# Two-layer trunk: gated LRU and mLSTM attention, then chunked state-space layer

A Trainium2 kernel in Tile, and a series of changes to it. Each change is traced through the code, then its result is given.

The kernel keeps the residual `acc` and its norm-weighted hi/lo float32r halves `xh` and `xl` in SBUF, each as 16 blocks of 128 features by 512 positions. `proj` streams weights through `load_w`, which splits each chunk into `hi` and `lo`, and `mm3` accumulates three TensorE products per 128-row block into one PSUM bank. The first layer projects four heads, spills q, k, v and gate rows to DRAM, then runs `lru_tile` while `attention` advances as a generator stepped by `tick()`. The second layer loops over eight groups, with `bcgen`, `pair`, `late` and the `fin` of each `ztile` as generators around the `xbc` projections, and the final projection and normalisation follow in two halves. Pools `L0`, `A`, `B` and `L1` share SBUF over time, and dependency tracking on tiles generates every semaphore and slot wait.

## The inputs

The reference program's inputs, by name, type and shape:

~~~text
x: float32 [1, 512, 2048]
e_norm: float32 [1, 2048]
e_w_in: float32 [1, 2048, 8192]
e_conv_l_w: float32 [1, 4, 2048]
e_conv_l_b: float32 [1, 2048]
e_lru_wa: float32 [1, 16, 128, 128]
e_lru_ba: float32 [1, 2048]
e_lru_wx: float32 [1, 16, 128, 128]
e_lru_bx: float32 [1, 2048]
e_lru_lam: float32 [1, 2048]
e_conv_m_w: float32 [1, 4, 2048]
e_conv_m_b: float32 [1, 2048]
e_w_q: float32 [1, 4, 512, 256]
e_w_k: float32 [1, 4, 512, 256]
e_w_v: float32 [1, 4, 512, 512]
e_w_o: float32 [1, 4, 512, 512]
e_w_if: float32 [1, 4096, 8]
e_b_if: float32 [1, 8]
e_m_norm: float32 [1, 4, 512]
e_w_out: float32 [1, 4096, 2048]
o_norm: float32 [1, 2048]
o_w_in: float32 [1, 2048, 10304]
o_conv_w: float32 [1, 4, 6144]
o_conv_b: float32 [1, 6144]
o_dt_bias: float32 [1, 64]
o_a_log: float32 [1, 64]
o_d_skip: float32 [1, 64]
o_gnorm: float32 [1, 4096]
o_w_out: float32 [1, 4096, 2048]
final_norm: float32 [2048]
~~~

## The kernel

This version passes the check below.

~~~python
from contextlib import ExitStack
import numpy as np
import concourse.bass as bass
import concourse.tile as tile
from concourse import mybir
from concourse._compat import with_exitstack
F32 = mybir.dt.float32
F32R = mybir.dt.float32r
AF = mybir.ActivationFunctionType
ALU = mybir.AluOpType
PSUM = bass.MemoryType.PSUM
DRAM = bass.MemoryType.DRAM
P = 128
S = 512
D = 2048
KD = D // P
EPS = 1e-6
NH = 4
NG = 8
_W = [
    ("e_norm", 16),
    ("ident", 128), ("mask", 128), ("ones", 128), ("gsel", 36), ("o_norm", 16), ("f_norm", 16),
    ("cl_w", 64), ("cl_b", 16), ("ba", 16), ("bx", 16), ("lam", 16),
    ("cm_w", 64), ("cm_b", 16), ("m_norm", 16), ("b_i", 1), ("b_f", 1),
    ("oc_w", 192), ("oc_b", 48), ("dskip", 32), ("gnorm", 32),
    ("dt_b", 1), ("a_log", 1),
]
OFF = {}
_o = 0
for _n, _c in _W:
    OFF[_n] = (_o, _c)
    _o += _c
NPAR = _o
@with_exitstack
def trunk(ctx, tc, x_t, par, w_in0, w_qkvo, w_lru, w_if, w_out0, w_in1, w_out1, out):
    nc = tc.nc
    v, sc, gp, pe = nc.vector, nc.scalar, nc.gpsimd, nc.tensor
    MUL, ADD, SUB, MAX, MIN = ALU.mult, ALU.add, ALU.subtract, ALU.max, ALU.min
    cst = ctx.enter_context(tc.tile_pool(name="cst", bufs=1))
    wp = ctx.enter_context(tc.tile_pool(name="wp", bufs=3))
    pmm = ctx.enter_context(tc.tile_pool(name="pmm", bufs=3, space=PSUM))
    pax = ctx.enter_context(tc.tile_pool(name="pax", bufs=4, space=PSUM))
    pon = ctx.enter_context(tc.tile_pool(name="pon", bufs=1, space=PSUM))
    dr = ctx.enter_context(tc.tile_pool(name="dr", bufs=1, space=DRAM))
    def dma(o, i):
        return nc.sync.dma_start(o, i)
    prm = cst.tile([P, NPAR], F32, name="prm")
    def pc(name, j=0, n=1):
        o = OFF[name][0] + j
        return prm[:, o:o + n]
    ident = pc("ident", 0, 128)
    mask = pc("mask", 0, 128)
    ones = pc("ones", 0, 128)
    eps = cst.tile([P, 1], F32, name="eps")
    v.memset(eps, EPS)
    r_bc = cst.tile([P, S], F32, name="r_bc")
    acc_t = cst.tile([P, KD, S], F32, name="acc")
    acc = [acc_t[:, k] for k in range(KD)]
    xh = [cst.tile([P, S], F32R, name=f"xh{k}") for k in range(KD)]
    xl = [cst.tile([P, S], F32R, name=f"xl{k}") for k in range(KD)]
    xpairs = list(zip(xh, xl))
    raws = [cst.tile([P, S + 3], F32, name=f"raw{i}") for i in range(2)]
    for t in raws:
        v.memset(t[:, 0:3], 0.0)
    raw_i = [0]
    def next_raw():
        raw_i[0] += 1
        return raws[raw_i[0] % len(raws)]
    gens = []
    def spawn(g):
        gens.append([0, g])
        step(gens[-1])
    def step(e):
        try:
            e[0] = next(e[1])
        except StopIteration:
            gens.remove(e)
    def tick():
        for e in list(gens):
            e[0] -= 1
            if e[0] <= 0:
                step(e)
    def drain():
        while gens:
            tick()
    def load_w(src, n=512, dst=None):
        with tc.high_priority(offset=3000):
            raw = wp.tile([P, 512], F32, tag="wraw", name="wraw")
            if dst is None:
                hi = wp.tile([P, 512], F32R, tag="whi", name="whi", bufs=4)
                lo = wp.tile([P, 512], F32R, tag="wlo", name="wlo", bufs=4)
            else:
                hi, lo = dst
            nc.sync.dma_start(raw[:, :n], src)
            sc.copy(hi[:, :n], raw[:, :n])
            v.tensor_tensor(lo[:, :n], raw[:, :n], hi[:, :n].bitcast(F32), op=SUB)
        return hi, lo
    def mm3(ps, w, mov, first, last):
        (wh, wl), (mh, ml) = w, mov
        pe.matmul(ps, wh, mh, start=first, stop=False)
        pe.matmul(ps, wh, ml, start=False, stop=False)
        pe.matmul(ps, wl, mh, start=False, stop=last)
    def proj(ps, chunks, mov):
        n = len(mov)
        i = 0
        for c, src in enumerate(chunks):
            hi, lo = load_w(src)
            for kk in range(4):
                ks = slice(kk * P, (kk + 1) * P)
                mm3(ps, (hi[:, ks], lo[:, ks]), mov[i], i == 0, i == n - 1)
                i += 1
            if c < len(chunks) - 1:
                tick()
    def split(hi, lo, src):
        sc.copy(hi, src)
        v.tensor_tensor(lo, src, hi.bitcast(F32), op=SUB)
    def mmt(name="mm"):
        return pmm.tile([P, S], F32, tag="mm", name=name)
    def axt(name="ax"):
        return pax.tile([P, S], F32, tag="ax", name=name)
    def recip(dst, src, w=S):
        for o in range(0, w, P):
            v.reciprocal(dst[:, o:o + P], src[:, o:o + P])
    def rstd(dst, ssqs, n, tmp, w=S):
        ps = axt("rs")
        for i, q in enumerate(ssqs):
            pe.matmul(ps[:, :w], ones, q, start=(i == 0), stop=(i == len(ssqs) - 1))
        sc.activation(tmp, ps[:, :w], AF.Sqrt, bias=eps, scale=1.0 / n)
        recip(dst, tmp, w)
    def log1p(dst, e, t1, t2):
        v.tensor_scalar(t1, e, 2.0, None, op0=ADD)
        v.reciprocal(t1, t1)
        v.tensor_tensor(t1, e, t1, op=MUL)
        v.tensor_tensor(t2, t1, t1, op=MUL)
        v.tensor_scalar(dst, t2, 1.0 / 15, 1.0 / 13, op0=MUL, op1=ADD)
        for c in (11, 9, 7, 5, 3, 1):
            v.tensor_tensor(dst, dst, t2, op=MUL)
            v.tensor_scalar(dst, dst, 1.0 / c, None, op0=ADD)
        v.scalar_tensor_tensor(dst, t1, 2.0, dst, op0=MUL, op1=MUL)
    def softplus(dst, x, s, t0, t1, t2):
        v.scalar_tensor_tensor(t0, x, -1.0, x, op0=MUL, op1=MAX)
        sc.activation(t0, t0, AF.Exp, scale=-1.0)
        log1p(dst, t0, t1, t2)
        v.tensor_scalar(t0, x, s, 0.0, op0=MUL, op1=MAX)
        v.tensor_tensor(dst, dst, t0, op=ADD)
    def conv(dst, raw, w, b):
        sc.activation(dst, raw[:, 3:3 + S], AF.Identity, bias=b, scale=w[:, 3:4])
        for i in range(3):
            v.scalar_tensor_tensor(dst, raw[:, i:i + S], w[:, i:i + 1], dst, op0=MUL, op1=ADD)
    def prenorm(k, norm):
        sc.mul(xh[k], acc[k], pc(norm, k))
        v.scalar_tensor_tensor(xl[k], acc[k], pc(norm, k), xh[k].bitcast(F32), op0=MUL, op1=SUB)
    def sumsq(src, first, ssq, sq, eng=gp):
        if first:
            sc.activation(ssq, src, AF.Square)
        else:
            sc.activation(sq, src, AF.Square)
            eng.tensor_tensor(ssq, ssq, sq, op=ADD)
    def outproj(w_out, g, ys, js, done=None):
        for j in js:
            ps = mmt("po")
            proj(ps, [w_out[j, g]], ys)
            v.tensor_tensor(acc[j], acc[j], ps, op=ADD)
            if done is not None:
                done(j)
            tick()
    def cols(w, j):
        return [w[j, c] for c in range(4)]
    qd = [dr.tile([2, P, S], F32, name=f"qd{h}") for h in range(NH)]
    kd = [dr.tile([2, P, S], F32, name=f"kd{h}") for h in range(NH)]
    vd = [dr.tile([P, 4, S], F32, name=f"vd{h}") for h in range(NH)]
    od = [dr.tile([4, P, S], F32, name=f"od{h}") for h in range(NH)]
    md = dr.tile([2 * NH, S], F32, name="md")
    pL0 = tc.tile_pool(name="L0", bufs=1)
    L0 = pL0.__enter__()
    sp = [L0, 7]
    def st(name="s"):
        return sp[0].tile([P, S], F32, tag="s", name=name, bufs=sp[1])
    nlam = L0.tile([P, 16], F32, name="nlam")
    aiT = L0.tile([P, 16], F32, name="aiT")
    ln = [L0.tile([P, 16], F32, name=f"ln{i}") for i in range(3)]
    n0 = OFF["ident"][0]
    dma(prm[:, :n0], par[:, :n0])
    dma(acc_t[:, 0:1], x_t[:, 0:1])
    dma(acc_t[:, 1:2], x_t[:, 1:2])
    for k in range(2, KD, 2):
        dma(acc_t[:, k:k + 2], x_t[:, k:k + 2])
        if k == 4:
            dma(prm[:, n0:], par[:, n0:])
    for k in range(KD):
        prenorm(k, "e_norm")
    ssq0 = [st("ssq0"), st("ssq0b")]
    for k in range(KD):
        sumsq(acc[k], k < 2, ssq0[k % 2], None if k < 2 else st("sq"), gp if k % 2 else v)
    def yslot(name):
        return (L0.tile([P, S], F32R, tag="yh", name=name + "h", bufs=8),
                L0.tile([P, S], F32R, tag="yl", name=name + "l", bufs=8))
    pA = tc.tile_pool(name="A", bufs=1)
    PA = pA.__enter__()
    wif = PA.tile([P, 32, 8], F32, name="wif")
    dma(wif, w_if)
    ps_g = pon.tile([P, S], F32, tag="on", name="ps_g")
    v.memset(ps_g, 0.0)
    gcount = [0]
    def gate_mm(kt, rhs):
        for i in range(4):
            pe.matmul(ps_g[32 * i:32 * i + 8, :], wif[:, kt[i]], rhs[i],
                      start=(gcount[0] == 0), stop=(gcount[0] == 7), tile_position=(0, 32 * i))
        gcount[0] += 1
    for h in range(NH):
        xm, xc = [], []
        for t in range(4):
            j = 4 * h + t
            ps = mmt("xm")
            proj(ps, cols(w_in0, 16 + j), xpairs)
            if j == 0:
                rstd(r_bc, ssq0, D, st("std"))
            raw = next_raw()
            v.tensor_tensor(raw[:, 3:], ps, r_bc, op=MUL)
            m = yslot("xm")
            split(m[0], m[1], raw[:, 3:])
            xm.append(m)
            a = st("ca")
            conv(a, raw, pc("cm_w", 4 * j, 4), pc("cm_b", j))
            s = st("cs")
            sc.activation(s, a, AF.Sigmoid)
            v.tensor_tensor(a, a, s, op=MUL)
            c = yslot("xc")
            split(c[0], c[1], a)
            xc.append(c)
            tick()
            if j == 0:
                softplus(nlam, pc("lam", 0, 16), -1.0, *ln)
                v.tensor_scalar(nlam, nlam, -8.0, None, op0=MUL)
        zm = []
        for t in range(4):
            j = 4 * h + t
            ps = mmt("zm")
            proj(ps, cols(w_in0, 48 + j), xpairs)
            z = PA.tile([P, S], F32, tag="zm", name="zm", bufs=4)
            v.tensor_tensor(z, ps, r_bc, op=MUL)
            s = st("zs")
            sc.activation(s, z, AF.Sigmoid)
            v.scalar_tensor_tensor(z, z, pc("m_norm", j), s, op0=MUL, op1=MUL)
            zm.append(z)
            tick()
        def vgen(vt, h, t):
            yield 1
            pt = axt("vtr")
            for s in range(4):
                pe.transpose(pt[:, s * P:(s + 1) * P], vt[:, s * P:(s + 1) * P], ident)
            vn = PA.tile([P, 4, P], F32, tag="vn", name="vn", bufs=2)
            sc.copy(vn.rearrange("p a b -> p (a b)"), pt)
            dma(vd[h][:, :, t * P:(t + 1) * P], vn)
        def ggen(kt, rhs):
            yield 2
            gate_mm(kt, rhs)
        vts = []
        for t in range(4):
            ps = mmt("v")
            proj(ps, [w_qkvo[h, 4 + t]], xm)
            vt = PA.tile([P, S], F32, tag="vt", name="vt", bufs=5)
            sc.copy(vt, ps)
            vts.append(vt)
            spawn(vgen(vt, h, t))
            tick()
        spawn(ggen([16 + 4 * h + t for t in range(4)], vts))
        for t in range(4):
            ps = mmt("o")
            proj(ps, [w_qkvo[h, 8 + t]], xm)
            s = st("os")
            sc.activation(s, ps, AF.Sigmoid)
            v.tensor_tensor(zm[t], zm[t], s, op=MUL)
            dma(od[h][t], zm[t])
            tick()
        qk = []
        for t in range(4):
            ps = mmt("qk")
            proj(ps, [w_qkvo[h, t]], xc)
            q = PA.tile([P, S], F32, tag="qk", name="qk", bufs=4)
            if t < 2:
                sc.copy(q, ps)
                dma(qd[h][t], q)
            else:
                sc.activation(q, ps, AF.Copy, scale=1.0 / 16)
                dma(kd[h][t - 2], q)
            qk.append(q)
            tick()
        spawn(ggen([2 * h, 2 * h + 1, 8 + 2 * h, 9 + 2 * h], qk))
    def gates():
        yield 4
        g_s = st("gs")
        sc.copy(g_s, ps_g)
        yield 1
        pg = axt("pg")
        pe.matmul(pg[0:36], pc("gsel", 0, 36), g_s, start=True, stop=True)
        g_i, g_f, g_t0, g_t1, g_t2 = [st(f"g{i}")[0:4] for i in range(5)]
        g_G = st("gG")[0:4]
        v.tensor_scalar(g_i, pg[0:4], pc("b_i")[0:4], None, op0=ADD)
        sc.copy(g_f, pg[32:36])
        v.tensor_scalar(g_f, g_f, pc("b_f")[0:4], None, op0=ADD)
        softplus(g_G, g_f, -1.0, g_t0, g_t1, g_t2)
        for c in range(4):
            cs = slice(c * P, (c + 1) * P)
            v.tensor_tensor_scan(g_t0[:, cs], ones[0:4], g_G[:, cs],
                                 0.0 if c == 0 else g_t0[:, c * P - 1:c * P], op0=MUL, op1=ADD)
        v.tensor_tensor(g_i, g_i, g_t0, op=ADD)
        v.tensor_tensor_scan(g_t1, g_i, g_i, 0.0, op0=MAX, op1=MAX)
        v.tensor_tensor(g_t2, g_t0, g_t1, op=SUB)
        sc.activation(g_t2, g_t2, AF.Exp)
        dma(md[0:NH], g_t1)
        dma(md[NH:2 * NH], g_t2)
        yield 4
        pt = axt("aitr")
        for s in range(4):
            pe.transpose(pt[:, 4 * s:4 * s + 4], g_i[:, s * P:(s + 1) * P], ident[0:4, 0:4])
        sc.copy(aiT, pt[:, 0:16])
    def lru_tile(j, out_y):
        ps = mmt("xl")
        proj(ps, cols(w_in0, j), xpairs)
        raw = next_raw()
        v.tensor_tensor(raw[:, 3:], ps, r_bc, op=MUL)
        xc = PB.tile([P, S], F32, tag="xc", name="xc", bufs=2)
        conv(xc, raw, pc("cl_w", 4 * j, 4), pc("cl_b", j))
        ch = PB.tile([P, S], F32R, tag="ch", name="ch", bufs=1)
        cl = PB.tile([P, S], F32R, tag="cl", name="cl", bufs=1)
        split(ch, cl, xc)
        tick()
        psz = mmt("zl")
        proj(psz, cols(w_in0, 32 + j), xpairs)
        z = PB.tile([P, S], F32, tag="z", name="z", bufs=1)
        v.tensor_tensor(z, psz, r_bc, op=MUL)
        wh, wl = load_w(w_lru[j], 256)
        pr, pi = axt("pr"), axt("pi")
        for b, pg in ((0, pr), (1, pi)):
            ws = slice(b * P, (b + 1) * P)
            mm3(pg, (wh[:, ws], wl[:, ws]), (ch, cl), True, True)
        r = st("r")
        i = st("i")
        s = st("zs")
        sc.activation(r, pr, AF.Sigmoid, bias=pc("ba", j))
        sc.activation(i, pi, AF.Sigmoid, bias=pc("bx", j))
        sc.activation(s, z, AF.Sigmoid)
        v.tensor_tensor(z, z, s, op=MUL)
        v.tensor_tensor(i, i, xc, op=MUL)
        v.tensor_scalar(r, r, nlam[:, j:j + 1], None, op0=MUL)
        a = st("a")
        sc.activation(a, r, AF.Exp)
        sc.activation(r, r, AF.Tanh, scale=-1.0)
        a2 = st("a2")
        sc.activation(a2, a, AF.Square)
        v.scalar_tensor_tensor(r, a2, 1.0, r, op0=ADD, op1=MUL)
        sc.activation(r, r, AF.Sqrt)
        v.tensor_tensor(i, i, r, op=MUL)
        v.tensor_tensor_scan(r, a, i, 0.0, op0=MUL, op1=ADD)
        v.tensor_tensor(r, r, z, op=MUL)
        y = yslot("yl")
        split(y[0], y[1], r)
        out_y.append(y)
        tick()
    def attention(h, out_y):
        def at(name):
            return PB.tile([P, S], F32, tag="at", name=name, bufs=6)
        q = [at("q") for _ in range(2)]
        k = [at("k") for _ in range(2)]
        for t in range(2):
            dma(q[t], qd[h][t])
            dma(k[t], kd[h][t])
        M, em = at("M"), at("em")
        dma(M, md[h].partition_broadcast(P))
        dma(em, md[NH + h].partition_broadcast(P))
        yield 2
        pt = []
        for j in range(4):
            n = S - j * P
            p = PB.tile([P, n], F32, tag=f"P{j}", name="Pt", bufs=1)
            v.tensor_scalar(p, M[:, j * P:], aiT[:, 4 * j + h:4 * j + h + 1], 0.0, op0=SUB, op1=MAX)
            sc.activation(p, p, AF.Exp, scale=-1.0)
            gp.tensor_tensor(p[:, :P], p[:, :P], mask, op=MUL)
            pt.append(p)
        yield 1
        for j in range(4):
            n = S - j * P
            ps = axt("S")
            for t in range(2):
                pe.matmul(ps[:, :n], k[t][:, j * P:(j + 1) * P], q[t][:, j * P:],
                          start=(t == 0), stop=(t == 1))
            v.tensor_tensor(pt[j], pt[j], ps[:, :n], op=MUL)
            if j == 1:
                yield 1
        psum = st("psum")
        sc.copy(psum, pt[0])
        for j in range(1, 4):
            gp.tensor_tensor(psum[:, j * P:], psum[:, j * P:], pt[j], op=ADD)
        yield 2
        hs = []
        for t in range(4):
            pn = axt("num")
            V = PB.tile([P, 4, P], F32, tag="V", name="V", bufs=2)
            dma(V, vd[h][:, :, t * P:(t + 1) * P])
            for j in range(4):
                pe.matmul(pn[:, j * P:], V[:, j], pt[j], start=(j == 0), stop=(j == 3))
            if t == 0:
                pd = axt("den")
                pe.matmul(pd, ones, psum, start=True, stop=True)
                ad = st("ad")
                sc.activation(ad, pd, AF.Abs)
                v.tensor_tensor(em, em, ad, op=MAX)
                recip(em, em)
                ssq = st("ssq")
            hh = at("h")
            v.tensor_tensor(hh, pn, em, op=MUL)
            hs.append(hh)
            sumsq(hh, t == 0, ssq, None if t == 0 else st("sq"))
            yield 1
        yield 2
        rstd(ssq, [ssq], S, st("std"))
        for t in range(4):
            og = PB.tile([P, S], F32, tag="og", name="og", bufs=1)
            dma(og, od[h][t])
            v.tensor_tensor(og, og, ssq, op=MUL)
            v.tensor_tensor(hs[t], hs[t], og, op=MUL)
            y = yslot("ym")
            split(y[0], y[1], hs[t])
            out_y.append(y)
    spawn(gates())
    first = True
    for g in range(4):
        yl, ym = [], []
        for t in range(4):
            if first:
                ps0 = None
                drain_gates = True
                first = False
                pB = None
                PB = None
                while gens:
                    tick()
                pA.__exit__(None, None, None)
                pB = tc.tile_pool(name="B", bufs=1)
                PB = pB.__enter__()
            lru_tile(4 * g + t, yl)
            if t == 0:
                spawn(attention(g, ym))
        drain()
        ssq1 = st("ssq1") if g == 3 else None
        def last(j):
            prenorm(j, "o_norm")
            sumsq(acc[j], j == 0, ssq1, None if j == 0 else st("sq"))
        outproj(w_out0, 4 + g, ym, range(KD))
        outproj(w_out0, g, yl, range(KD), done=last if g == 3 else None)
    std1 = st("std")
    pL1 = None
    dad = dr.tile([64, S], F32, name="dad")
    ed = dr.tile([64, S], F32, name="ed")
    dcd = dr.tile([64, 2], F32, name="dcd")
    ps = mmt("dt")
    proj(ps, cols(w_in1, 80), xpairs)
    rstd(r_bc, [ssq1], D, std1)
    pB.__exit__(None, None, None)
    pL0.__exit__(None, None, None)
    L1 = ctx.enter_context(tc.tile_pool(name="L1", bufs=1))
    sp[0], sp[1] = L1, 6
    def lt(tag, bufs=1, shape=(P, S), dt=F32):
        return L1.tile(list(shape), dt, tag=tag, name=tag, bufs=bufs)
    dasT, dtT, dwT = [lt(n, shape=(P, 4, 64)) for n in ("dasT", "dtT", "dwT")]
    dcb = lt("dcb", shape=(P, 64, 2))
    na = lt("na", shape=(P, 1))[0:64]
    dc = lt("dc", shape=(P, 2))[0:64]
    def dtgen():
        d0 = st("d0")[0:64]
        dt = st("dt")[0:64]
        t0, t1, t2 = st("t0")[0:64], st("t1")[0:64], st("t2")[0:64]
        v.tensor_tensor(d0, ps[0:64], r_bc[0:64], op=MUL)
        v.tensor_scalar(d0, d0, pc("dt_b")[0:64], None, op0=ADD)
        softplus(dt, d0, 1.0, t0, t1, t2)
        sc.activation(na, pc("a_log")[0:64], AF.Exp)
        v.tensor_scalar(na, na, -1.0, None, op0=MUL)
        v.tensor_scalar(t0, dt, na, None, op0=MUL)
        for c in range(4):
            cs = slice(c * P, (c + 1) * P)
            v.tensor_tensor_scan(d0[:, cs], ones[0:64], t0[:, cs], 0.0, op0=MUL, op1=ADD)
            sc.activation(t1[:, cs], d0[:, cs], AF.Exp, scale=-1.0, bias=d0[:, (c + 1) * P - 1:(c + 1) * P])
        dma(dad, d0)
        sc.activation(t2, d0, AF.Exp)
        dma(ed, t2)
        v.tensor_copy(dc, t2.rearrange("p (c l) -> p c l", l=P)[:, 1:3, P - 1])
        dma(dcd, dc)
        dma(dcb.rearrange("p a b -> p (a b)"), dcd.rearrange("a b -> (a b)").partition_broadcast(P))
        v.tensor_tensor(t1, t1, dt, op=MUL)
        yield 8
        for src, dst in ((d0, dasT), (dt, dtT), (t1, dwT)):
            pt = axt("dtr")
            for c in range(4):
                pe.transpose(pt[:, c * 64:(c + 1) * 64], src[:, c * P:(c + 1) * P], ident[0:64, 0:64])
            sc.copy(dst.rearrange("p a b -> p (a b)"), pt[:, 0:256])
    def yslot1(name):
        return lt("yh", 6, dt=F32R), lt("yl", 6, dt=F32R)
    def xbc(j, dst):
        ps = mmt("xbc")
        proj(ps, cols(w_in1, 32 + j), xpairs)
        raw = next_raw()
        v.tensor_tensor(raw[:, 3:], ps, r_bc, op=MUL)
        conv(dst, raw, pc("oc_w", 4 * j, 4), pc("oc_b", j))
        s = st("xs")
        sc.activation(s, dst, AF.Sigmoid)
        v.tensor_tensor(dst, dst, s, op=MUL)
    def bcgen(G):
        Bt, Ct = G["Bt"], G["Ct"]
        CB, Bn = lt("CB", shape=(P, 4, P)), lt("Bn", shape=(P, 3 * P))
        G["CB"], G["Bn"] = CB, Bn
        yield 3
        ps = axt("CB")
        for c in range(4):
            cs = slice(c * P, (c + 1) * P)
            pe.matmul(ps[:, cs], Bt[:, cs], Ct[:, cs], start=True, stop=True)
        v.tensor_tensor(CB, ps.rearrange("p (c l) -> p c l", l=P),
                        mask.unsqueeze(1).to_broadcast([P, 4, P]), op=MUL)
        ps = axt("Btr")
        for c in range(3):
            cs = slice(c * P, (c + 1) * P)
            pe.transpose(ps[:, cs], Bt[:, cs], ident)
        sc.copy(Bn, ps[:, :3 * P])
    def pair(G, t, xs):
        Ct, CB, Bn = G["Ct"], G["CB"], G["Bn"]
        j = 4 * G["g"] + t
        h0 = 2 * j
        pts = []
        dabs = []
        for e in range(2):
            dab = lt("dab", 2)
            dma(dab, dad[h0 + e].partition_broadcast(P))
            dabs.append(dab)
        E = lt("E", 1)
        dma(E[0:64], ed[h0].partition_broadcast(64))
        dma(E[64:128], ed[h0 + 1].partition_broadcast(64))
        yield 3
        ps = axt("xtr")
        for c in range(4):
            cs = slice(c * P, (c + 1) * P)
            pe.transpose(ps[:, cs], xs[:, cs], ident)
        p4 = ps.rearrange("p (c h d) -> p c h d", h=2, d=64)
        xdt = lt("xdt", 2, (P, 4, P))
        xw = lt("xw", 2, (P, 3, P))
        v.tensor_tensor(xw.rearrange("p c (h d) -> p c h d", d=64), p4[:, 0:3],
                        dwT[:, 0:3, h0:h0 + 2].unsqueeze(3).to_broadcast([P, 3, 2, 64]), op=MUL)
        v.tensor_tensor(xdt.rearrange("p c (h d) -> p c h d", d=64), p4,
                        dtT[:, :, h0:h0 + 2].unsqueeze(3).to_broadcast([P, 4, 2, 64]), op=MUL)
        for e in range(2):
            pt = lt("Pt", 2, (P, 4, P))
            for c in range(4):
                v.tensor_scalar(pt[:, c], dabs[e][:, c * P:(c + 1) * P], dasT[:, c, h0 + e:h0 + e + 1], 0.0,
                                op0=SUB, op1=MIN)
            sc.activation(pt, pt, AF.Exp)
            v.tensor_tensor(pt, pt, CB, op=MUL)
            pts.append(pt)
        yield 2
        pst = axt("st")
        for c in range(3):
            cs = slice(c * P, (c + 1) * P)
            pe.matmul(pst[:, cs], Bn[:, cs], xw[:, c], start=True, stop=True)
        Sx = lt("Sx", 1, (P, 3, P))
        sc.copy(Sx[:, 0], pst[:, 0:P])
        for c in (1, 2):
            v.tensor_tensor(Sx[:, c].rearrange("p (h d) -> p h d", d=64),
                            Sx[:, c - 1].rearrange("p (h d) -> p h d", d=64),
                            dcb[:, h0:h0 + 2, c - 1].unsqueeze(2).to_broadcast([P, 2, 64]), op=MUL)
            v.tensor_tensor(Sx[:, c], Sx[:, c], pst[:, c * P:(c + 1) * P], op=ADD)
        pd = axt("yd")
        for c in range(4):
            for e in range(2):
                pe.matmul(pd[e * 64:(e + 1) * 64, c * P:(c + 1) * P], xdt[:, c, e * 64:(e + 1) * 64],
                          pts[e][:, c], start=True, stop=True)
        v.scalar_tensor_tensor(xs, xs, pc("dskip", j), pd, op0=MUL, op1=ADD)
        yield 1
        po = axt("yo")
        for c in range(1, 4):
            cs = slice(c * P, (c + 1) * P)
            pe.matmul(po[:, cs], Sx[:, c - 1], Ct[:, cs], start=True, stop=True)
        v.tensor_tensor(E[:, P:], E[:, P:], po[:, P:], op=MUL)
        v.tensor_tensor(xs[:, P:], xs[:, P:], E[:, P:], op=ADD)
        G["y"][t] = xs
    def ztile(G, t):
        j = 4 * G["g"] + t
        ps = mmt("z")
        proj(ps, cols(w_in1, j), xpairs)
        z = lt("z", 1)
        v.tensor_tensor(z, ps, r_bc, op=MUL)
        s = st("zs")
        sc.activation(s, z, AF.Sigmoid)
        v.tensor_tensor(z, z, s, op=MUL)
        def fin():
            while G["y"][t] is None:
                yield 1
            y = G["y"][t]
            v.tensor_tensor(y, y, z, op=MUL)
            if t == 0:
                G["ssq"] = lt("ssq")
            sumsq(y, t == 0, G["ssq"], None if t == 0 else st("sq"))
            G["n"] += 1
        spawn(fin())
    def late(G):
        while G["n"] < 4:
            yield 1
        yield 2
        ssq = G["ssq"]
        rstd(ssq, [ssq], S, st("std"))
        for t in range(4):
            y = G["y"][t]
            v.scalar_tensor_tensor(y, y, pc("gnorm", 4 * G["g"] + t), ssq, op0=MUL, op1=MUL)
            p = yslot1("y")
            split(p[0], p[1], y)
            G["out"].append(p)
    spawn(dtgen())
    prev = None
    for g in range(NG):
        G = dict(g=g, y=[None] * 4, n=0, out=[])
        G["Bt"], G["Ct"] = lt("Bt"), lt("Ct")
        xbc(32 + g, G["Bt"])
        tick()
        xbc(40 + g, G["Ct"])
        spawn(bcgen(G))
        tick()
        def q(lo, hi):
            if prev is not None:
                assert len(prev["out"]) == 4
                outproj(w_out1, prev["g"], prev["out"], range(lo, hi))
        for t in range(4):
            xs = lt("xs", 5)
            xbc(4 * g + t, xs)
            spawn(pair(G, t, xs))
            tick()
            if t == 1:
                q(0, 5)
        for t in range(4):
            ztile(G, t)
            tick()
            if t == 1:
                q(5, 10)
        spawn(late(G))
        q(10, 16)
        prev = G
    drain()
    wl = [load_w(w_out1[j, NG - 1], dst=(xh[j], xl[j])) for j in range(KD)]
    H = S // 2
    for hf in range(2):
        hs = slice(hf * H, (hf + 1) * H)
        ssq = st("ssq2")[:, :H]
        for j in range(KD):
            pst = mmt("po")
            for kk in range(4):
                ks = slice(kk * P, (kk + 1) * P)
                y = prev["out"][kk]
                mm3(pst[:, :H], (wl[j][0][:, ks], wl[j][1][:, ks]), (y[0][:, hs], y[1][:, hs]), kk == 0, kk == 3)
            a = acc[j][:, hs]
            v.tensor_tensor(a, a, pst[:, :H], op=ADD)
            sumsq(a, j == 0, ssq, None if j == 0 else st("sq")[:, :H])
            if j % 4 == 3:
                sc.mul(a, a, pc("f_norm", j))
        r = r_bc[:, hs]
        rstd(r, [ssq], D, st("std")[:, :H], H)
        for j in range(KD):
            a = acc[j][:, hs]
            if j % 4 == 3:
                gp.tensor_tensor(a, a, r, op=MUL)
            else:
                v.scalar_tensor_tensor(a, a, pc("f_norm", j), r, op0=MUL, op1=MUL)
            if j % 4 == 3:
                dma(out[hf, :, j - 3:j + 1], acc_t[:, j - 3:j + 1, hs])
def _cm(vec):
    return np.ascontiguousarray(vec.reshape(-1, P).T)
def _wpack(w, nch):
    k, n = w.shape
    return np.ascontiguousarray(
        w.reshape(nch, 4, P, n // P, P).transpose(3, 0, 2, 1, 4)).reshape(n // P, nch, P, 4 * P)
def _taps(w):
    t, c = w.shape
    return np.ascontiguousarray(w.reshape(t, c // P, P).transpose(2, 1, 0)).reshape(P, -1)
def _col(vec, at=0):
    o = np.zeros((P, 1), np.float32)
    o[at:at + vec.shape[0], 0] = vec
    return o
def _pack(i):
    i = {k: np.asarray(a) for k, a in i.items()}
    gsel = np.zeros((P, 36), np.float32)
    for b in range(4):
        for c in range(2 * NH):
            gsel[32 * b + c, c if c < NH else 32 + c - NH] = 1.0
    par = {
        "ident": np.eye(P, dtype=np.float32),
        "mask": np.triu(np.ones((P, P), np.float32)),
        "ones": np.ones((P, P), np.float32),
        "gsel": gsel,
        "e_norm": _cm(i["e_norm"][0]), "o_norm": _cm(i["o_norm"][0]), "f_norm": _cm(i["final_norm"]),
        "cl_w": _taps(i["e_conv_l_w"][0]), "cl_b": _cm(i["e_conv_l_b"][0]),
        "ba": _cm(i["e_lru_ba"][0]), "bx": _cm(i["e_lru_bx"][0]), "lam": _cm(i["e_lru_lam"][0]),
        "cm_w": _taps(i["e_conv_m_w"][0]), "cm_b": _cm(i["e_conv_m_b"][0]),
        "m_norm": _cm(i["e_m_norm"][0].reshape(-1)),
        "b_i": _col(i["e_b_if"][0, :NH]), "b_f": _col(i["e_b_if"][0, NH:]),
        "oc_w": _taps(i["o_conv_w"][0]), "oc_b": _cm(i["o_conv_b"][0]),
        "dskip": _cm(np.repeat(i["o_d_skip"][0], 64)), "gnorm": _cm(i["o_gnorm"][0]),
        "dt_b": _col(i["o_dt_bias"][0]), "a_log": _col(i["o_a_log"][0]),
    }
    par = np.concatenate([par[n] for n, _ in _W], axis=1)
    w_if = i["e_w_if"][0].reshape(32, P, 2 * NH).transpose(1, 0, 2)
    qkvo = np.stack([
        np.concatenate([_wpack(i[n][0, h], 1)[:, 0] for n in ("e_w_q", "e_w_k", "e_w_v", "e_w_o")])
        for h in range(NH)])
    w1 = i["o_w_in"][0]
    w1 = np.concatenate([w1, np.zeros((D, 64), np.float32)], axis=1)
    return {
        "x_t": np.ascontiguousarray(i["x"][0].T.reshape(KD, P, S).transpose(1, 0, 2)),
        "par": np.ascontiguousarray(par),
        "w_in0": _wpack(i["e_w_in"][0], 4),
        "w_qkvo": np.ascontiguousarray(qkvo),
        "w_lru": np.concatenate([i["e_lru_wa"][0], i["e_lru_wx"][0]], axis=2),
        "w_if": np.ascontiguousarray(w_if),
        "w_out0": _wpack(i["e_w_out"][0], 8),
        "w_in1": _wpack(w1, 4),
        "w_out1": _wpack(i["o_w_out"][0], 8),
    }
def kernel(**inputs):
    import concourse.bacc as bacc
    from concourse.bass_utils import run_bass_kernel_spmd
    packed = _pack(inputs)
    nc = bacc.Bacc("TRN2", target_bir_lowering=False, num_devices=1)
    arrays, args = {}, []
    for name, a in packed.items():
        arrays[f"in_{name}_dram"] = a
        args.append(nc.dram_tensor(f"in_{name}_dram", a.shape, F32, kind="ExternalInput").ap())
    args.append(nc.dram_tensor("out_0_dram", (2, P, KD, S // 2), F32, kind="ExternalOutput").ap())
    with tile.TileContext(nc) as tc:
        trunk(tc, *args)
    r = run_bass_kernel_spmd(nc, [arrays], core_ids=[0])
    o = r.results[0]["out_0_dram"]
    return np.ascontiguousarray(o.transpose(0, 3, 2, 1)).reshape(1, S, D)
~~~

## The check

Each version is built for the chip and then run in the instruction-level simulator with its race detector on. The run must end, and the outputs must be finite and agree with the reference within bounds. A version can fail by a data race (a PSUM bank conflict among them), a semaphore race, a deadlock, NaN or inf, wrong values, a read of memory that it has not written, or a refusal by the build. The simulator fills memory that was never written with NaN and refuses most reads of bytes that still belong to an earlier tile. Tile gives a tile its slot at its first write; tiles of one tag take their slots in the order in which the code first writes them, while other ready work may be reordered; a deadlock over slots is found when the kernel is built.

## Change 1, to the kernel above

~~~diff
--- before.py
+++ after.py
@@ -87,8 +87,8 @@
         with tc.high_priority(offset=3000):
             raw = wp.tile([P, 512], F32, tag="wraw", name="wraw")
             if dst is None:
-                hi = wp.tile([P, 512], F32R, tag="whi", name="whi", bufs=4)
-                lo = wp.tile([P, 512], F32R, tag="wlo", name="wlo", bufs=4)
+                hi = wp.tile([P, 512], F32R, tag="whi", name="whi")
+                lo = wp.tile([P, 512], F32R, tag="wlo", name="wlo")
             else:
                 hi, lo = dst
             nc.sync.dma_start(raw[:, :n], src)
@@ -118,15 +118,12 @@
         return pmm.tile([P, S], F32, tag="mm", name=name)
     def axt(name="ax"):
         return pax.tile([P, S], F32, tag="ax", name=name)
-    def recip(dst, src, w=S):
-        for o in range(0, w, P):
-            v.reciprocal(dst[:, o:o + P], src[:, o:o + P])
     def rstd(dst, ssqs, n, tmp, w=S):
         ps = axt("rs")
         for i, q in enumerate(ssqs):
             pe.matmul(ps[:, :w], ones, q, start=(i == 0), stop=(i == len(ssqs) - 1))
         sc.activation(tmp, ps[:, :w], AF.Sqrt, bias=eps, scale=1.0 / n)
-        recip(dst, tmp, w)
+        v.reciprocal(dst, tmp)
     def log1p(dst, e, t1, t2):
         v.tensor_scalar(t1, e, 2.0, None, op0=ADD)
         v.reciprocal(t1, t1)
@@ -200,7 +197,6 @@
     wif = PA.tile([P, 32, 8], F32, name="wif")
     dma(wif, w_if)
     ps_g = pon.tile([P, S], F32, tag="on", name="ps_g")
-    v.memset(ps_g, 0.0)
     gcount = [0]
     def gate_mm(kt, rhs):
         for i in range(4):
@@ -328,7 +324,7 @@
         tick()
         psz = mmt("zl")
         proj(psz, cols(w_in0, 32 + j), xpairs)
-        z = PB.tile([P, S], F32, tag="z", name="z", bufs=1)
+        z = PB.tile([P, S], F32, tag="z", name="z", bufs=2)
         v.tensor_tensor(z, psz, r_bc, op=MUL)
         wh, wl = load_w(w_lru[j], 256)
         pr, pi = axt("pr"), axt("pi")
@@ -406,7 +402,7 @@
                 ad = st("ad")
                 sc.activation(ad, pd, AF.Abs)
                 v.tensor_tensor(em, em, ad, op=MAX)
-                recip(em, em)
+                v.reciprocal(em, em)
                 ssq = st("ssq")
             hh = at("h")
             v.tensor_tensor(hh, pn, em, op=MUL)
@@ -416,7 +412,7 @@
         yield 2
         rstd(ssq, [ssq], S, st("std"))
         for t in range(4):
-            og = PB.tile([P, S], F32, tag="og", name="og", bufs=1)
+            og = PB.tile([P, S], F32, tag="og", name="og", bufs=2)
             dma(og, od[h][t])
             v.tensor_tensor(og, og, ssq, op=MUL)
             v.tensor_tensor(hs[t], hs[t], og, op=MUL)
@@ -453,7 +449,7 @@
     pL1 = None
     dad = dr.tile([64, S], F32, name="dad")
     ed = dr.tile([64, S], F32, name="ed")
-    dcd = dr.tile([64, 2], F32, name="dcd")
+    dcd = dr.tile([64, 4], F32, name="dcd")
     ps = mmt("dt")
     proj(ps, cols(w_in1, 80), xpairs)
     rstd(r_bc, [ssq1], D, std1)
@@ -464,9 +460,9 @@
     def lt(tag, bufs=1, shape=(P, S), dt=F32):
         return L1.tile(list(shape), dt, tag=tag, name=tag, bufs=bufs)
     dasT, dtT, dwT = [lt(n, shape=(P, 4, 64)) for n in ("dasT", "dtT", "dwT")]
-    dcb = lt("dcb", shape=(P, 64, 2))
+    dcb = lt("dcb", shape=(P, 64, 4))
     na = lt("na", shape=(P, 1))[0:64]
-    dc = lt("dc", shape=(P, 2))[0:64]
+    dc = lt("dc", shape=(P, 4))[0:64]
     def dtgen():
         d0 = st("d0")[0:64]
         dt = st("dt")[0:64]
@@ -484,7 +480,7 @@
         dma(dad, d0)
         sc.activation(t2, d0, AF.Exp)
         dma(ed, t2)
-        v.tensor_copy(dc, t2.rearrange("p (c l) -> p c l", l=P)[:, 1:3, P - 1])
+        v.tensor_copy(dc, t2.rearrange("p (c l) -> p c l", l=P)[:, :, P - 1])
         dma(dcd, dc)
         dma(dcb.rearrange("p a b -> p (a b)"), dcd.rearrange("a b -> (a b)").partition_broadcast(P))
         v.tensor_tensor(t1, t1, dt, op=MUL)
@@ -564,7 +560,7 @@
         for c in (1, 2):
             v.tensor_tensor(Sx[:, c].rearrange("p (h d) -> p h d", d=64),
                             Sx[:, c - 1].rearrange("p (h d) -> p h d", d=64),
-                            dcb[:, h0:h0 + 2, c - 1].unsqueeze(2).to_broadcast([P, 2, 64]), op=MUL)
+                            dcb[:, h0:h0 + 2, c].unsqueeze(2).to_broadcast([P, 2, 64]), op=MUL)
             v.tensor_tensor(Sx[:, c], Sx[:, c], pst[:, c * P:(c + 1) * P], op=ADD)
         pd = axt("yd")
         for c in range(4):
@@ -584,7 +580,7 @@
         j = 4 * G["g"] + t
         ps = mmt("z")
         proj(ps, cols(w_in1, j), xpairs)
-        z = lt("z", 1)
+        z = lt("z", 2)
         v.tensor_tensor(z, ps, r_bc, op=MUL)
         s = st("zs")
         sc.activation(s, z, AF.Sigmoid)
~~~

The change resizes several tile tags, replaces `recip` with whole-row reciprocals, drops the memset of `ps_g`, and widens `dcd`, `dcb` and `dc` to four columns. Two things are to be checked: whether pools `L0` with `B`, and later `L1`, fit in SBUF with the resized tags, and whether every element of `ps_g` that `sc.copy(g_s, ps_g)` reads has been written with a finite value.

Sizes are bytes per partition. `cst` is 108,544 and `wp`, now nine slots of 2,048, is 18,432. `L0` has 23 such slots plus 320, so 47,424. `B` has 16 such slots plus 5,120 for `P0` to `P3`, so 37,888. Together they take 212,288 of about 212,992 (208 KiB). `L1`, with two `z` slots and a 1,024-byte `dcb`, is 84,032, and beside `cst` and `wp` makes 211,008. Both arrangements fit.

`gate_mm` is the only remaining writer of `ps_g`. It writes `ps_g[32 * i:32 * i + 8, :]` for four values of `i`, so its eight calls cover 32 partitions. `sc.copy(g_s, ps_g)` reads all 128. Partitions 8-31, 40-63, 72-95 and 104-127, 96 in all, have no writer once `v.memset(ps_g, 0.0)` is gone, so the copy reads unwritten PSUM.

The zero rows of `gsel` would cancel finite leftovers, but 0 times NaN is NaN. The Trainium skill's PSUM page says data persists from earlier kernels, so a chip is exposed too.

Verdict: it reads memory that it has not written, or goes out of bounds.

Result: the version read memory that it had not written, or went out of bounds.

~~~text
RuntimeError: Attempt to read data for psum tensor ps_g_232 (id: 1) accessed memory that's partially uninitialized
~~~

## Change 2, to the kernel above

~~~diff
--- before.py
+++ after.py
@@ -328,7 +328,7 @@
         tick()
         psz = mmt("zl")
         proj(psz, cols(w_in0, 32 + j), xpairs)
-        z = PB.tile([P, S], F32, tag="z", name="z", bufs=1)
+        z = PB.tile([P, S], F32, tag="z", name="z", bufs=2)
         v.tensor_tensor(z, psz, r_bc, op=MUL)
         wh, wl = load_w(w_lru[j], 256)
         pr, pi = axt("pr"), axt("pi")
~~~

The change gives the tag `z` in pool `B`, written by `lru_tile`, two slots instead of one. Two things are to be checked: whether each `z` holds its slot until `v.tensor_tensor(r, r, z, op=MUL)` has read it, and whether pools `L0` and `B`, with one more [P, S] float32 slot, fit in SBUF beside `cst` and `wp`.

Each `lru_tile` call first writes `z` with `v.tensor_tensor(z, psz, r_bc, op=MUL)`, multiplies it in place by `s`, and reads it last in `v.tensor_tensor(r, r, z, op=MUL)`. All three are recorded in that call, before the next call's `z`, and a tile's release depends on all its accessors. No `z` loses its slot before the last read, with one slot or two.

Sizes are bytes per partition. `cst` is 49 rows of 2,048 plus 8,192 for `prm`, `eps` and the two `raw` tiles: 108,544. `wp` is 11 slots of 2,048: 22,528. `L0` is `s` 7, `yh` 8 and `yl` 8 slots plus five 64-byte tiles: 47,424. `B` is `xc` 2, `ch` 1, `cl` 1, `z` 2, `at` 6, `V` 2 and `og` 1, 15 slots or 30,720, plus 5,120 for `P0` to `P3`: 35,840.

The sum is 214,336. A partition offers at most 224 KiB less 16 KiB of descriptor scratch, 212,992. `L0` stays open while `B` is opened, so `B` is at least 1,344 bytes too large and its allocation is refused.

Verdict: the build refuses it.

Result: the version was refused by the build.

~~~text
ValueError: Not enough space for pool "B" with 35 kb per partition, max_allocated=0 in MemoryType.SB. There was 33.53125 kb per partition left
  Pool allocated at kernel.py:441
  line 733, in kernel: trunk(tc, *args)
~~~

## Change 3, to the kernel above

~~~diff
--- before.py
+++ after.py
@@ -87,8 +87,8 @@
         with tc.high_priority(offset=3000):
             raw = wp.tile([P, 512], F32, tag="wraw", name="wraw")
             if dst is None:
-                hi = wp.tile([P, 512], F32R, tag="whi", name="whi", bufs=4)
-                lo = wp.tile([P, 512], F32R, tag="wlo", name="wlo", bufs=4)
+                hi = wp.tile([P, 512], F32R, tag="whi", name="whi")
+                lo = wp.tile([P, 512], F32R, tag="wlo", name="wlo")
             else:
                 hi, lo = dst
             nc.sync.dma_start(raw[:, :n], src)
~~~

The change removes `bufs=4` from the `whi` and `wlo` tiles in `load_w`, so both tags take the default of three slots from pool `wp`. Two things are to be checked: whether a waiting `load_w` always gets a `whi` and `wlo` slot without a cycle of waits, and whether each pair stays intact until the last `mm3` that reads it.

`proj` calls `load_w(src)`, then issues four `mm3` calls, 12 matmuls on that pair, before its `tick()` and its next `load_w`. `lru_tile` issues its two `mm3` calls on `wh` and `wl` right after loading them. None of the spawned generators calls `load_w`, and the final 16 loads write `xh` and `xl` through `dst`. In code order, then, a pair's last reader stands before the next pair's first write.

With three slots, load n waits at most for the matmuls of an earlier pair. Those need that pair, a `ps` bank and moving operands, all produced by code before load n. First writes within a tag keep code order, and only ready work moves ahead despite `high_priority`, so a load without a slot blocks no matmul. Every wait points backwards and no circle forms.

Per block, `mm3` reads `wh` in two matmuls and `wl` in the third. Each matmul is an accessor of its tile, and the release depends on all accessors. The `sc.copy` or `v.tensor_tensor` that refills a slot therefore waits for the last of them, so both halves stay intact.

Verdict: it passes the check.

Result: the version passed the check.

## Change 4, to the kernel above

~~~diff
--- before.py
+++ after.py
@@ -406,7 +406,7 @@
                 ad = st("ad")
                 sc.activation(ad, pd, AF.Abs)
                 v.tensor_tensor(em, em, ad, op=MAX)
-                recip(em, em)
+                v.reciprocal(em, em)
                 ssq = st("ssq")
             hh = at("h")
             v.tensor_tensor(hh, pn, em, op=MUL)
~~~

The change replaces `recip(em, em)` in `attention`, which works in 128-column pieces, with one in-place `v.reciprocal(em, em)` over the whole row. Two things are to be checked: whether one instruction reading and writing the same `em` inverts every column exactly once, and whether each `v.tensor_tensor(hh, pn, em, op=MUL)` is ordered after that write.

`em` is one [P, 512] float32 tile of tag `at`. `recip` covered it in four disjoint pieces of 128 columns; the new instruction covers columns 0 to 511 once. Its input and output are the same access pattern, so element i is read from and written to the same address, and no output element lands on another element's unread input. The Trainium skill's page "VectorE: DVE Perf Modes" reports damage where an output partially overlaps its input at a shift. Here the shift is zero, and each column is inverted exactly once.

The code order when `t` is 0 is `v.tensor_tensor(em, em, ad, op=MAX)`, the reciprocal, then `v.tensor_tensor(hh, pn, em, op=MUL)`; the multiplies for `t` 1 to 3 come after later yields. All run on VectorE, whose pipeline flush alone does not protect a read after a write. The access history of `em` records the reciprocal as a writer of the whole row, so each of the four multiplies carries a dependency on it, and the generated waits enforce it. `em` keeps its slot through the fourth multiply, its last accessor.

Verdict: it passes the check.

Result: the version passed the check.
